# A change to a kernel

A Trainium2 kernel in Tile. Each change is traced through the code before it is run; then its result is given, and at the end why.

## The inputs

From the reference program:

~~~python
D_MODEL = 1024
BATCH = 1
SEQ = 512
DEPTH = 1
SSM_GROUP_CH = 16
SSM_WIDTH = D_MODEL // 2
SSM_GROUPS = SSM_WIDTH // SSM_GROUP_CH
SSM_STATE = 64
DT_MIN = 1e-3
DT_MAX = 1e-1
GMLP_WIDTH = D_MODEL // 2
GMLP_HEADS = 8
GMLP_HEAD_DIM = GMLP_WIDTH // GMLP_HEADS
CHUNK = 128
PROJ_WIDTH = SSM_WIDTH + 2 * GMLP_WIDTH + 2 * D_MODEL
N_EXPERTS = 32
TOP_K = 4
D_EXPERT = D_MODEL
SWIGLU_LIMIT = 7.0
SWIGLU_ALPHA = 1.702
ROUTE_BLOCK = 128
N_MOD = 6
EPS = 1e-6
kernel_name = 'hybrid_s5_gmlp_moe_block'
_first_inputs = setup_inputs
_narrow_inputs = setup_inputs
~~~

The reference program's inputs, by name, type and shape:

~~~text
x: float32 [1, 512, 1024]
c: float32 [1, 1024]
ada_w: float32 [1, 1024, 6144]
ada_b: float32 [1, 6144]
norm1_g: float32 [1, 1024]
w_in: float32 [1, 1024, 3584]
ssm_a_re: float32 [1, 32, 64]
ssm_a_im: float32 [1, 32, 64]
ssm_log_dt: float32 [1, 32]
ssm_b_re: float32 [1, 32, 64, 16]
ssm_b_im: float32 [1, 32, 64, 16]
ssm_c_re: float32 [1, 32, 16, 64]
ssm_c_im: float32 [1, 32, 16, 64]
ssm_d: float32 [1, 512]
ssm_glu_w: float32 [1, 512, 512]
ssm_glu_b: float32 [1, 512]
w_branch_a: float32 [1, 512, 1024]
gmlp_ln_g: float32 [1, 512]
gmlp_ln_b: float32 [1, 512]
gmlp_ws: float32 [1, 8, 128, 128]
gmlp_bs: float32 [1, 8, 128]
w_branch_b: float32 [1, 512, 1024]
w_out: float32 [1, 1024, 1024]
norm2_g: float32 [1, 1024]
router_w: float32 [1, 1024, 32]
router_b: float32 [1, 32]
moe_w_in: float32 [1, 32, 1024, 2048]
moe_b_in: float32 [1, 32, 2048]
moe_w_out: float32 [1, 32, 1024, 1024]
moe_b_out: float32 [1, 32, 1024]
final_g: float32 [1024]
~~~

## The kernel

This version passes the check below. Parts that the changes do not touch are left out, as marked.

~~~python
import math
from contextlib import ExitStack, nullcontext
import concourse.bass as bass
import concourse.tile as tile
from concourse import mybir
from concourse.bass import ds
from concourse._compat import with_exitstack
F32 = mybir.dt.float32
F32R = mybir.dt.float32r
BF16 = mybir.dt.bfloat16
I32 = mybir.dt.int32
U32 = mybir.dt.uint32
AF = mybir.ActivationFunctionType
OP = mybir.AluOpType
MAGIC = 12582912.0
TWO_PI_A = 6.28125
TWO_PI_B = 0.0019350051879882812
TWO_PI_C = 2.0 * math.pi - TWO_PI_A - TWO_PI_B
INV_TWO_PI = 1.0 / (2.0 * math.pi)
LN2_A = 0.693359375
LN2_B = math.log(2.0) - LN2_A
EPS = 1e-6
RSQRT_MAGIC = 1597463007.0
S, D = 512, 1024
NE, TOPK, DE = 32, 4, 1024
SLOT = 32
NBMAX = S // SLOT
LIMIT, ALPHA = 7.0, 1.702
def dap(src, offset, dims):
    return bass.AP(tensor=src.tensor, offset=src.offset + offset, ap=dims)
@with_exitstack
def tile_hybrid_block(ctx: ExitStack, tc: tile.TileContext, x, c, ada_w, ada_b, norm1_g, w_in,
# ... lines 33 to 37 left out
    v, sc, pe, gp = nc.vector, nc.scalar, nc.tensor, nc.gpsimd
    PS = bass.MemoryType.PSUM
    const = ctx.enter_context(tc.tile_pool(name="const", bufs=1))
    big = ctx.enter_context(tc.tile_pool(name="big", bufs=nh))
    dram = ctx.enter_context(tc.tile_pool(name="dram", bufs=1, space=bass.MemoryType.DRAM))
    front = ExitStack()
    sm = front.enter_context(tc.tile_pool(name="sm", bufs=1))
    sst = ExitStack()
    ssm = sst.enter_context(tc.tile_pool(name="ssm", bufs=1, side="right"))
    wst = ExitStack()
    wsp = wst.enter_context(tc.tile_pool(name="wsp", bufs=3))
    psg = front.enter_context(tc.tile_pool(name="psg", bufs=4, space=PS))
    psm = front.enter_context(tc.tile_pool(name="psm", bufs=4, space=PS))
    def H(shape, dt=F32, name="h"):
        return big.tile(shape, dt, tag="H", name=name)
    def G():
        return psg.tile([128, 512], F32, tag="g", name="g")
    def M():
        return psm.tile([128, 512], F32, tag="m", name="m")
    def dump(name, ap):
        if dbg is not None and name in dbg:
            gp.dma_start(dbg[name], ap)
    jp = sm.tile([128, 128], I32, name="jp")
    gp.iota(jp, pattern=[[1, 128]], base=0, channel_multiplier=-1)
    ident = const.tile([128, 128], F32, name="ident")
    v.tensor_scalar(ident, jp, 0.0, None, op0=OP.is_equal)
    halfpi = const.tile([128, 1], F32, name="halfpi")
    v.memset(halfpi, math.pi / 2)
    iota_c = sm.tile([128, 128], F32, name="iota_c")
    gp.iota(iota_c, pattern=[[1, 128]], base=0, channel_multiplier=0,
            allow_small_or_imprecise_dtypes=True)
    cR = sm.tile([8, 128], F32, name="cR")
    nc.sync.dma_start(cR, dap(c, 0, [[128, 8], [1, 128]]))
    def quarter_rows(src, offset, eng):
        t = wsp.tile([128, 256], F32, tag="rb", bufs=3, name="rb")
        for q in range(4):
            eng.dma_start(t[32 * q:32 * q + 32, :], dap(src, offset + 256 * q, [[0, 32], [1, 256]]))
        return t
# ... lines 76 to 78 left out
    def ada_load(vec):
        t = []
        for kk in range(4):
            w = H([128, 2, 1024], name="adaw")
            nc.sync.dma_start(w, dap(ada_w, 2 * kk * 128 * 6144 + vec * 1024,
                                     [[6144, 128], [128 * 6144, 2], [1, 1024]]))
            t.append(w)
        return t
# ... lines 87 to 102 left out
    def wload(src, width, k0, nk, col):
        w = H([128, nk, 512], name="wraw")
        nc.sync.dma_start(w, dap(src, k0 * 128 * width + col,
                                 [[width, 128], [128 * width, nk], [1, 512]]))
        return w
    def wloads(src, width, K, col):
        return [wload(src, width, k0, 4, col) for k0 in range(0, K, 4)]
    raw_in = [wloads(w_in, 3584, 8, 512 * g) for g in range(3)]
    rt = ssm.tile([128, 128], F32, name="rt")
    v.memset(rt, 0.0)
    sml = ssm.tile([128, 34], F32, name="sml")
# ... lines 114 to 123 left out
    def rsqrt_of(dst, ms, pool, n):
        t = pool.tile([128, n], F32, tag="rs_t", bufs=2, name="rs_t")
        u = pool.tile([128, n], F32, tag="rs_u", bufs=2, name="rs_u")
        v.tensor_scalar(t, ms, EPS, None, op0=OP.add)
        v.tensor_scalar(dst.bitcast(I32), t.bitcast(I32), -0.5, RSQRT_MAGIC, op0=OP.mult, op1=OP.add)
        for _ in range(3):
            v.tensor_mul(u, dst, dst)
            v.tensor_mul(u, u, t)
            v.tensor_scalar(u, u, -0.5, 1.5, op0=OP.mult, op1=OP.add)
            v.tensor_mul(dst, dst, u)
    ssq8, ssq = sm.tile([128, 2, 4], F32, name="ssq8"), sm.tile([128, 4], F32, name="ssq")
# ... lines 135 to 139 left out
    rstd1 = sm.tile([128, 4], F32, name="rstd1")
# ... lines 141 to 144 left out
    def split(dst_hi, dst_lo, src, lo=v):
        sc.activation(dst_hi, src, AF.Copy)
        lo.tensor_sub(dst_lo, src, dst_hi)
    def tt(shape, name):
        return ssm.tile([128] + list(shape), F32, name=name)
# ... lines 150 to 154 left out
    keep = sm.tile([128, 12], F32, name="keep")
# ... lines 156 to 172 left out
    ki = ssm.tile([128, 16], I32, name="ki")
# ... lines 174 to 179 left out
    def reduce_angle(dst, src, kt):
        v.tensor_scalar(kt, src, INV_TWO_PI, MAGIC, op0=OP.mult, op1=OP.add)
        v.tensor_scalar(kt, kt, MAGIC, None, op0=OP.subtract)
        v.scalar_tensor_tensor(dst, kt, -TWO_PI_A, src, op0=OP.mult, op1=OP.add)
        v.scalar_tensor_tensor(dst, kt, -TWO_PI_B, dst, op0=OP.mult, op1=OP.add)
        v.scalar_tensor_tensor(dst, kt, -TWO_PI_C, dst, op0=OP.mult, op1=OP.add)
        v.tensor_scalar(dst, dst, -math.pi, math.pi, op0=OP.max, op1=OP.min)
# ... lines 187 to 200 left out
    sc.activation(sh, r1, AF.Sin, scale=0.5)
    sc.activation(t2, r1, AF.Abs)
    sc.activation(cs, t2, AF.Sin, scale=-1.0, bias=halfpi)
    LB = tt([2, 4, 16], "LB")
    LC = tt([2, 4, 16], "LC")
# ... lines 206 to 209 left out
    def cmul(dr, di, ar, ai, br, bi, p, q):
        v.tensor_mul(p, ar, br)
        v.tensor_mul(q, ai, bi)
        v.tensor_sub(dr, p, q)
        v.tensor_mul(p, ar, bi)
        v.tensor_mul(q, ai, br)
        v.tensor_add(di, p, q)
# ... lines 217 to 239 left out
    CB = tt([2, 4, 16], "CB")
# ... lines 241 to 256 left out
    cT = sm.tile([128, 8], F32, name="cT")
    sc.activation(cT, cps[:, 0:8], AF.Silu)
    cTr = sm.tile([128, 8, 32], F32, name="cTr")
    v.tensor_copy(cTr, cT.unsqueeze(2).to_broadcast([128, 8, 32]))
    def ada_vec(vec, w):
        ps = M()
        for k in range(8):
            for q in range(4):
                pe.matmul(ps[32 * q:32 * q + 32, 0:256], cTr[:, k, :],
                          w[k // 2][:, k % 2, 256 * q:256 * q + 256], start=(k == 0), stop=(k == 7))
        return ps
    def to_cols(row, name):
        ps = M()
        for j in range(2):
            pe.transpose(ps[:, 128 * j:128 * j + 128], row[:, 128 * j:128 * j + 128], ident)
        col = sm.tile([128, 8], F32, name=name)
        v.tensor_copy(col.rearrange("p (q j) -> p q j", j=2),
                      ps[:, 0:256].rearrange("p (j q r) -> p q j r", j=2, q=4)[:, :, :, 0])
        return col
    with tc.high_priority():
        rv = wsp.tile([128, 512], F32, tag="t2", bufs=2, name="rv")[:, 0:256]
        ps = ada_vec(1, ada1)
        v.scalar_tensor_tensor(rv, ps[:, 0:256], 1.0, r_b1, op0=OP.add, op1=OP.add)
        rv1 = wsp.tile([128, 512], F32, tag="t2", bufs=2, name="rv")[:, 0:256]
        v.tensor_mul(rv1, rv, r_g1)
        a1 = to_cols(rv1, "a1")
        rv = wsp.tile([128, 512], F32, tag="t2", bufs=2, name="rv")[:, 0:256]
        ps = ada_vec(0, ada0)
# ... lines 285 to 288 left out
        for k in range(8):
# ... lines 290 to 293 left out
            h32 = wsp.tile([128, 512], F32, tag="t2", bufs=2, name="h32")
# ... lines 295 to 299 left out
    def product_steps(acts, channel_major, evac, raws, lo=v, stagger=0):
        K2 = len(acts) // 2
        ps = [G() for _ in range(4)]
        ws = []
        def step(kp, m):
            whi, wlo = ws[kp]
            ms = slice(128 * m, 128 * m + 128)
            for kk in range(2):
                k = 2 * kp + kk
                ahi, alo = acts[k]
                if channel_major:
                    trips = [(whi[:, kk, ms], ahi), (whi[:, kk, ms], alo), (wlo[:, kk, ms], ahi)]
                else:
                    trips = [(ahi[:, ms], whi[:, kk, :]), (ahi[:, ms], wlo[:, kk, :]),
                             (alo[:, ms], whi[:, kk, :])]
                for n, (l, r) in enumerate(trips):
                    pe.matmul(ps[m], l, r, start=(k == 0 and n == 0), stop=(k == 2 * K2 - 1 and n == 2))
        for kp in range(K2):
            raw = raws[kp // 2][:, 2 * (kp % 2):2 * (kp % 2) + 2, :]
            whi = wsp.tile([128, 2, 512], F32R, tag="whi", name="whi")
            wlo = wsp.tile([128, 2, 512], F32R, tag="wlo", name="wlo")
            split(whi, wlo, raw, lo)
            ws.append((whi, wlo))
            if kp < K2 - stagger:
                for m in range(4):
                    step(kp, m)
                    if kp == K2 - 1:
                        evac(m, ps[m])
                    elif stagger:
                        yield kp, m
                if not stagger:
                    yield kp, 3
        for m in range(4 if stagger else 0):
            for kp in range(K2 - stagger, K2):
                step(kp, m)
                if kp == K2 - 1:
                    evac(m, ps[m])
                yield kp, m
    def product(src, width, col, acts, channel_major, evac, raws=None, lo=v):
        for _ in product_steps(acts, channel_major, evac, raws or wloads(src, width, len(acts), col), lo):
            pass
    us = dram.tile([512, 4, 128], F32, name="us")
    zs = dram.tile([512, 4, 128], F32, name="zs")
    def evac_u(m, ps):
        t = wsp.tile([128, 4, 128], F32, tag="t2", bufs=2, name="uT")
        sc.activation(t, ps.rearrange("p (c t) -> p t c", t=4), AF.Copy)
        gp.dma_start(us[128 * m:128 * m + 128], t)
    product(w_in, 3584, 0, hT, True, evac_u, raws=raw_in[0])
    for a in range(2):
        ps = M()
# ... lines 350 to 353 left out
        for h in range(2):
            sc.activation(csel[64 * h:64 * h + 64, a], pv[64 * h:64 * h + 64, :, h, :], AF.Copy)
    def expand(dre, dim, coef, xre, xim, tmp, k0, neg):
        def cc(i):
            return coef[:, i, :, k0:k0 + 4].rearrange("p t k -> p k t").unsqueeze(3).to_broadcast([128, 4, 4, 16])
        def xx(a_):
            return a_[:, k0:k0 + 4].unsqueeze(2).to_broadcast([128, 4, 4, 16])
        re, im, p, q = [tmp[:, n].rearrange("p (k t h) -> p k t h", k=4, t=4) for n in range(4)]
        v.tensor_mul(p, cc(0), xx(xre))
        gp.tensor_mul(q, cc(1), xx(xim))
        v.tensor_sub(re, p, q)
        v.tensor_mul(p, cc(0), xx(xim))
        gp.tensor_mul(q, cc(1), xx(xre))
        if neg:
            v.scalar_tensor_tensor(im, p, -1.0, q, op0=OP.mult, op1=OP.subtract)
        else:
            v.tensor_add(im, p, q)
        for d, s_ in ((dre, re), (dim, im)):
            gp.memset(d, 0.0)
            for g in range(2):
                dv = d.rearrange("p k (t g h) -> p k t g h", t=4, g=2)
                sc.activation(dv[64 * g:64 * g + 64, :, :, g, :], s_[64 * g:64 * g + 64], AF.Copy)
    v.tensor_scalar(cneg, csel[:, 1], -1.0, None, op0=OP.mult)
    kps = psm.tile([128, 512], F32, tag="m", name="kps")
    BT = [H([128, 16, 128], name="BT") for _ in range(2)]
    for qd in range(4):
# ... lines 380 to 383 left out
        for j in range(4):
            pr = 4 * qd + j
            pe.matmul(kps[:, 16 * pr:16 * pr + 16], Be[0][:, j], csel[:, 0, pr], start=True, stop=False)
            pe.matmul(kps[:, 16 * pr:16 * pr + 16], Be[1][:, j], cneg[:, pr], start=False, stop=True)
        for a_ in range(2):
            ps = M()
            for j in range(4):
                pe.transpose(ps[:, 128 * j:128 * j + 128], Be[a_][:, j], ident)
            sc.activation(BT[a_][:, 4 * qd:4 * qd + 4].rearrange("p a b -> p (a b)"), ps, AF.Copy)
    pidx = ssm.tile([128, 4], F32, name="pidx")
    pi = sm.tile([128, 2], I32, name="pi")
# ... lines 395 to 399 left out
    for g in range(2):
        v.tensor_scalar(km[:, :, g], kps[:, 0:256].rearrange("p (k h) -> p k h", h=16),
                        pidx[:, g:g + 1], None, op0=OP.mult)
    v.tensor_mul(kd[96:128], ident[96:128, 96:128].unsqueeze(1).to_broadcast([32, 16, 32]),
                 d_c[96:128].unsqueeze(2).to_broadcast([32, 16, 32]))
    kmv = km.rearrange("p k g h -> p k (g h)")
    v.tensor_add(kmv[96:128], kmv[96:128], kd[96:128])
    IM = H([128, 16, 4, 32], name="IM")
# ... lines 408 to 410 left out
    CC = [H([128, 16, 128], name="CC") for _ in range(2)]
    for qd in range(4):
        ex = H([128, 2, 4, 256], name="ex")
        qs = slice(4 * qd, 4 * qd + 4)
        expand(CC[0][:, qs], CC[1][:, qs], LC, csel[:, 0], csel[:, 1], ex[:, 1], 4 * qd, True)
    ct, st = H([128, 16, 128], name="ct"), H([128, 16, 128], name="st")
    icb = iota_c.unsqueeze(1).to_broadcast([128, 16, 128])
    gp.tensor_mul(ct, ph.unsqueeze(2).to_broadcast([128, 16, 128]), icb)
    v.tensor_scalar(ct, ct, MAGIC, MAGIC, op0=OP.add, op1=OP.subtract)
    for pr in range(16):
        v.scalar_tensor_tensor(st[:, pr], iota_c, phh[:, pr:pr + 1], ct[:, pr], op0=OP.mult, op1=OP.subtract)
        v.scalar_tensor_tensor(st[:, pr], iota_c, phl[:, pr:pr + 1], st[:, pr], op0=OP.mult, op1=OP.add)
    v.tensor_scalar(st, st, -0.5, 0.5, op0=OP.max, op1=OP.min)
    sc.activation(ct, st, AF.Abs)
    sc.activation(ct, ct, AF.Sin, scale=-6.2831845, bias=halfpi)
    sc.activation(st, st, AF.Sin, scale=6.2831845)
    dump("IM", IM)
    dump("BT0", BT[0])
# ... lines 429 to 435 left out
    U = H([128, 16, 128], name="U")
# ... lines 437 to 440 left out
    for qd in range(4):
# ... lines 442 to 456 left out
        for a in range(2):
            for j in range(4):
                js = slice(128 * j, 128 * j + 128)
                v.tensor_tensor_scan(wk[:, 2 + a, js], e4[:, k0 + j:k0 + j + 1].to_broadcast([128, 128]),
                                     wk[:, a, js], 0.0, op0=OP.mult, op1=OP.add)
        ss = wsp.tile([128, 2, 4, 129], F32, tag="ss", bufs=1, name="ss")
        v.memset(ss[:, :, :, 0:1], 0.0)
# ... lines 464 to 473 left out
        ps = M()
# ... lines 475 to 493 left out
    sig = {}
    def gate(g, half, lo):
        sig[g, half] = t = H([128, 4, 512], name="sig")
        product(w_in, 3584, 1536 + 1024 * g + 512 * half, hT, True,
                lambda m, ps, t=t: sc.activation(t[:, m], ps, AF.Sigmoid), lo=lo)
    rows4 = dram.tile([4, 1024], F32, name="rows4")
    def ada_row(vec, r, col=None):
        rb_ = quarter_rows(ada_b, 1024 * vec, gp)
        ps = ada_vec(vec, ada_load(vec))
        rv = wsp.tile([128, 512], F32, tag="t2", bufs=2, name="rv")[:, 0:256]
        if vec == 4:
            g2_ = quarter_rows(norm2_g, 0, gp)
            v.scalar_tensor_tensor(rv, ps[:, 0:256], 1.0, rb_, op0=OP.add, op1=OP.add)
            v.tensor_mul(rv, rv, g2_)
        else:
            v.tensor_add(rv, ps[:, 0:256], rb_)
        gp.dma_start(dap(rows4, 1024 * r, [[256, 4], [1, 256]]), rv[0:128:32, :])
        return to_cols(rv, col) if col else None
    gate(0, 0, gp)
    gate(0, 1, gp)
# ... lines 514 to 518 left out
    for hh in range(2):
        ps = M()
        for j in range(4):
            pe.transpose(ps[:, 128 * j:128 * j + 128], wsr[:, 0, 4 * hh + j], ident)
        sc.activation(wsr[:, 1, 4 * hh:4 * hh + 4].rearrange("p a b -> p (a b)"), ps, AF.Copy)
    lnr = H([128, 2, 512], name="lnr")
    gp.dma_start(lnr[:, 0], dap(gmlp_ln_g, 0, [[0, 128], [1, 512]]))
    gp.dma_start(lnr[:, 1], dap(gmlp_ln_b, 0, [[0, 128], [1, 512]]))
    bst, mv = sm.tile([128, 4, 6], F32, name="bst"), sm.tile([128, 4, 2], F32, name="mv")
# ... lines 528 to 530 left out
    rstdv = sm.tile([128, 4], F32, name="rstdv")
    rsqrt_of(rstdv, mv[:, :, 1], sm, 4)
    for i in range(4):
        v.tensor_scalar(gv[:, i], gv[:, i], mv[:, i, 0:1], rstdv[:, i:i + 1], op0=OP.subtract, op1=OP.mult)
        v.tensor_mul(gv[:, i], gv[:, i], lnr[:, 0])
        v.tensor_add(gv[:, i], gv[:, i], lnr[:, 1])
    for hh in range(4):
        ps = M()
        for j in range(2):
            hd = 2 * hh + j
            hs = slice(64 * hd, 64 * hd + 64)
            o = ps[:, 256 * j:256 * j + 256].rearrange("p (n c) -> p n c", n=4)
            pe.matmul(o, wsr[:, 1, hd], gv[:, :, hs], start=True, stop=True)
            v.scalar_tensor_tensor(gu[:, :, hs], o, bs_c[:, hd:hd + 1], gu[:, :, hs], op0=OP.add, op1=OP.mult)
    umhi, umlo = H([128, 4, 512], F32R, name="umhi"), H([128, 4, 512], F32R, name="umlo")
    for k in range(4):
        ps = M()
# ... lines 548 to 557 left out
    raw_b.append(wloads(w_branch_b, 1024, 4, 512))
    for half in range(2):
        t = sig[1, half]
        product(w_branch_b, 1024, 512 * half, umT, True,
                lambda m, ps, t=t: v.tensor_mul(t[:, m], ps, t[:, m]), raws=raw_b[half])
    sst.close()
    mc = ctx.enter_context(tc.tile_pool(name="mc", bufs=1, side="right", reuse_waits="tile"))
# ... lines 565 to 572 left out
    bhl = H([128, 2, 768], F32R, name="bhl")
    sc.activation(bhl, braw, AF.Copy)
    v.tensor_sub(bhl[64:128], braw[64:128], bhl[64:128].bitcast(F32))
    qsel = mc.tile([128, 3, 128], F32, bufs=1, name="qsel")
    esel = mc.tile([128, 16], F32, bufs=1, name="esel")
# ... lines 578 to 596 left out
    def evac_glu(m, ps):
        t = wsp.tile([128, 512], F32, tag="t2", bufs=2, name="gs")
        sc.activation(t, ps, AF.Sigmoid, bias=glu_bc[:, m:m + 1])
        v.tensor_mul(zt[:, m], t, zt[:, m])
        split(ahi[:, m], alo[:, m], zt[:, m])
    ada_row(5, 3)
    raw_a = [wloads(w_branch_a, 1024, 4, 512 * half) for half in range(2)]
    raw_o = [wloads(w_out, 1024, 8, 512 * half) for half in range(2)]
    g1 = H([128, 1024], name="g1")
    gp.dma_start(g1, dap(rows4, 0, [[0, 128], [1, 1024]]))
    for half in range(2):
        for t in raw_o[half]:
            gp.tensor_mul(t, t, g1[:, 512 * half:512 * half + 512].unsqueeze(1).to_broadcast([128, 4, 512]))
    product(ssm_glu_w, 512, 0, [(zhi[:, k], zlo[:, k]) for k in range(4)], True, evac_glu, raws=raw_g)
    mhi = [H([128, 4, 512], F32R, name="mhi") for _ in range(2)]
    mlo = [H([128, 4, 512], F32R, name="mlo") for _ in range(2)]
    aT = [(ahi[:, k], alo[:, k]) for k in range(4)]
    for half in range(2):
        def evac_a(m, ps, half=half):
            t = sig[0, half][:, m]
            tv = t.rearrange("p (c t) -> p c t", t=4)
            v.tensor_mul(tv, ps.rearrange("p (t c) -> p c t", t=4), tv)
            mm = wsp.tile([128, 512], F32, tag="t2", bufs=2, name="mm")
            v.tensor_add(mm, t, sig[1, half][:, m])
            split(mhi[half][:, m], mlo[half][:, m], mm)
            if half == 0 and m == 0:
                dump("m0", mm)
        product(w_branch_a, 1024, 512 * half, aT, True, evac_a, raws=raw_a[half])
    mT = [(mhi[k // 4][:, k % 4], mlo[k // 4][:, k % 4]) for k in range(8)]
    W = {}
    def weight_loads():
        for e in range(n_exp):
            W[e] = ([], [])
            for k in range(8):
                t = H([128, 2, 1024], name="wi")
                nc.sync.dma_start(t, dap(moe_w_in, (e * 1024 + 128 * k) * 2048, [[2048, 128], [1, 2048]]))
                W[e][0].append(t)
                yield
            for k in range(4):
                t = H([128, 2, 1024], name="wo")
                nc.sync.dma_start(t, dap(moe_w_out, (e * 1024 + 256 * k) * 1024,
                                         [[1024, 128], [128 * 1024, 2], [1, 1024]]))
                W[e][1].append(t)
                yield
    loads, loaded = weight_loads(), [0]
    def prefetch(upto_):
        while loaded[0] < upto_ and next(loads, 1) is None:
            loaded[0] += 1
    bc = H([128, 2, 1024], name="bc")
    for r in range(2):
        gp.dma_start(bc[:, r], dap(rows4, 1024 * (r + 1), [[0, 128], [1, 1024]]))
    g2row, sh2row = bc[:, 0], bc[:, 1]
    x2 = []
    for i in range(2):
        t = H([128, 2, 1024], name="x2")
        gp.dma_start(t, dap(x, i * 256 * 1024, [[1024, 128], [128 * 1024, 2], [1, 1024]]))
        x2.append(t)
    gate2q = mc.tile([128, 256], F32, bufs=1, name="gate2q")
    gate2h = mc.tile([128, 512], F32, bufs=1, name="gate2h")
# ... lines 656 to 659 left out
    acc = dram.tile([S + 64, 1024], F32, name="acc")
    hrow = dram.tile([S, 1024], F32, name="hrow")
    acc4, acc2 = acc.rearrange("t (q d) -> (t q) d", q=4), acc.rearrange("t (q d) -> (t q) d", q=2)
    hrow4, hrow2 = hrow.rearrange("t (q d) -> (t q) d", q=4), hrow.rearrange("t (q d) -> (t q) d", q=2)
    rx, oh = H([128, 2048], name="rx"), H([128, 16, 128], name="oh")
    rv = rx[:, 0:1024].rearrange("p (a n e) -> p a n e", n=2, e=32)
    rep32 = [rx[:, 1024 + 128 * j:1152 + 128 * j] for j in range(4)]
    rw = rx[:, 1536:1792].rearrange("p (k e) -> p k e", k=8)
    iota_r, zrow = rx[:, 1792:1920], oh.rearrange("p a b -> p (a b)")[:, 0:512]
    gp.memset(zrow, 0.0)
    gp.dma_start(dap(acc, S * 1024, [[512, 128], [1, 512]]), zrow)
    gp.dma_start(rw, dap(router_w, 0, [[32, 128], [128 * 32, 8], [1, 32]]))
    rb = oh.rearrange("p a b -> p (a b)")[0:1, 640:672]
    gp.dma_start(rb, dap(router_b, 0, [[0, 1], [1, 32]]))
    one_row = oh.rearrange("p a b -> p (a b)")[0:1, 512:640]
    v.memset(one_row, 1.0)
    cps = M()
# ... lines 677 to 682 left out
    v.tensor_copy(lbias, cps[:, 0:32])
    v.tensor_mul(rw, rw, g2c.unsqueeze(2).to_broadcast([128, 8, 32]))
    tri = sm.tile([128, 128], BF16, name="tri")
    v.tensor_scalar(tri, jp, 0.0, None, op0=OP.is_gt)
    ones = sm.tile([128, 128], BF16, name="ones")
    v.memset(ones, 1.0)
    pidf = sm.tile([128, 3], F32, name="pidf")
    pii = sm.tile([128, 2], I32, name="pii")
    v.tensor_scalar(pii[:, 0:1], pi[:, 0:1], 5, None, op0=OP.arith_shift_right)
    v.tensor_scalar(pii[:, 1:2], pi[:, 0:1], 6, None, op0=OP.arith_shift_right)
    v.tensor_copy(pidf[:, 0:1], pi[:, 0:1])
    v.tensor_copy(pidf[:, 1:3], pii)
    ptok, pq, pj2 = [pidf[:, n:n + 1] for n in range(3)]
    offs = mc.tile([128, 4], F32, name="offs")
    v.tensor_scalar(offs[:, 0:1], pq, -4.0, None, op0=OP.add)
    v.tensor_sub(offs[:, 1:2], ptok, pq)
    v.tensor_scalar(offs[:, 1:2], offs[:, 1:2], float(4 * S + 4), None, op0=OP.add)
    v.tensor_scalar(offs[:, 2:3], pj2, -2.0, None, op0=OP.add)
    v.tensor_sub(offs[:, 3:4], ptok, pj2)
    v.tensor_scalar(offs[:, 3:4], offs[:, 3:4], float(2 * S + 2), None, op0=OP.add)
    rep64 = sm.tile([128, 128], F32, name="rep64")
    gp.iota(iota_r, pattern=[[0, 2], [1, 64]], base=0, channel_multiplier=0,
            allow_small_or_imprecise_dtypes=True)
    v.tensor_scalar(rep64, iota_r, ptok, None, op0=OP.is_equal)
    gp.iota(iota_r, pattern=[[0, 4], [1, 32]], base=0, channel_multiplier=0,
            allow_small_or_imprecise_dtypes=True)
    for j in range(4):
        v.tensor_scalar(rep32[j], iota_r, 32.0 * j, ptok, op0=OP.add, op1=OP.is_equal)
    tok4 = sm.tile([128, 4], F32, name="tok4")
    for i in range(4):
        v.tensor_scalar(tok4[:, i:i + 1], ptok, float(128 * i + 1), None, op0=OP.add)
    h2s = [H([128, 2, 1024], name="h2") for _ in range(2)]
    hx = wsp.tile([128, 2, 4, 129], F32, tag="ss", bufs=1, name="hx").rearrange("p a b c -> p (a b c)")
    ssq2, rstd2 = sm.tile([128, 2, 4], F32, name="ssq2"), sm.tile([128, 4], F32, name="rstd2")
    lg = sm.tile([128, 4, 32], F32, name="lg")
    m8, i8 = sm.tile([128, 4, 8], F32, name="m8"), sm.tile([128, 4, 8], U32, name="i8")
    idf, wts, wsum = [sm.tile([128, 4, n], F32, name=m) for n, m in ((4, "idf"), (4, "wts"), (1, "wsum"))]
    msk = sm.tile([128, 4, 32], BF16, name="msk")
    pos = mc.tile([128, 16], F32, name="pos")
    i32 = iota_c[:, 0:32].unsqueeze(1).to_broadcast([128, 4, 32])
    sc.activation(wsum[:, 0], iota_c[:, 0:1], AF.Exp)
    iota_l = mc.tile([128, 128], F32, name="iota_l")
    gp.tensor_copy(iota_l, iota_c)
    def transposes(i, j):
        xx = x2[i // 2][:, i % 2, 512 * j:512 * j + 512]
        ps = M()
        for k in range(4):
            pe.transpose(ps[:, 128 * k:128 * k + 128], xx[:, 128 * k:128 * k + 128], ident)
        xT = wsp.tile([128, 512], F32, tag="t2", bufs=2, name="xT")
        sc.activation(xT, ps, AF.Copy)
        sc.activation(hx[:, 0:512], xx, AF.Square, scale=1.0 / 32.0, accum_out=ssq2[:, j, i:i + 1])
        return xT
    def logits(i, j, xT):
        ps = M()
        for k in range(4):
            pe.matmul(ps[:, 0:32], xT[:, 128 * k:128 * k + 128], rw[:, 4 * j + k], start=(k == 0), stop=(k == 3))
        if j == 0:
            sc.activation(lg[:, i], ps[:, 0:32], AF.Copy)
        else:
            choose(i, ps[:, 0:32])
    def add_x(half):
        def f(m, ps):
            xx = x2[m // 2][:, m % 2]
            hs = slice(512 * half, 512 * half + 512)
            v.tensor_add(xx[:, hs], ps, xx[:, hs])
            if half:
                prefetch(pf[m])
                gp.dma_start(acc[128 * m:128 * m + 128], xx)
        return f
    mks = [None] * 4
    def choose(i, lps):
        xx, y = x2[i // 2][:, i % 2], rstd2[:, i:i + 1]
        t, u = [sm.tile([128, 1], F32, tag=n, bufs=2, name=n) for n in ("rs1", "rs2")]
        v.tensor_scalar(t, ssq2[:, 0, i:i + 1], ssq2[:, 1, i:i + 1], EPS, op0=OP.add, op1=OP.add)
        v.tensor_scalar(y.bitcast(I32), t.bitcast(I32), -0.5, RSQRT_MAGIC, op0=OP.mult, op1=OP.add)
        v.tensor_scalar(t, t, -0.5, None, op0=OP.mult)
        for _ in range(3):
            v.tensor_scalar(u, y, y, t, op0=OP.mult, op1=OP.mult)
            v.scalar_tensor_tensor(y, u, 1.5, y, op0=OP.add, op1=OP.mult)
        v.tensor_add(lg[:, i], lps, lg[:, i])
        v.scalar_tensor_tensor(lg[:, i], lg[:, i], y, lbias, op0=OP.mult, op1=OP.add)
        v.max(m8[:, i], lg[:, i])
        v.max_index(i8[:, i], m8[:, i], lg[:, i])
        v.tensor_copy(idf[:, i], i8[:, i, 0:4])
        mk = mks[i] = hx[:, 512 + 128 * i:640 + 128 * i].rearrange("p (a b) -> p a b", a=4)
        v.tensor_tensor(mk, idf[:, i].unsqueeze(2).to_broadcast([128, 4, 32]), i32, op=OP.is_equal)
        with nc.allow_low_precision("sums of four zeros or ones"):
            v.reduce_sum(msk[:, i], mk.rearrange("p k e -> p e k"), axis=mybir.AxisListType.X)
        h2 = h2s[i // 2][:, i % 2]
        if i < 3:
            sc.activation(h2, xx, AF.Copy, scale=y)
            gp.tensor_mul(h2, h2, g2row)
            gp.tensor_add(h2, h2, sh2row)
            gp.dma_start(hrow[128 * i:128 * i + 128], h2)
    def positions(i):
        mk, ns = mks[i], slice(4 * i, 4 * i + 4)
        pps = M()
        pe.matmul(pps[:, 0:32], tri, msk[:, i], start=True, stop=(i == 0))
        for j in range(i):
            pe.matmul(pps[:, 0:32], ones, msk[:, j], start=False, stop=(j == i - 1))
        pr = rv[:, ns, 0]
        v.tensor_mul(pr, mk, pps[:, 0:32].unsqueeze(1).to_broadcast([128, 4, 32]))
        v.reduce_sum(pos[:, ns], pr, axis=mybir.AxisListType.X)
        v.tensor_sub(wts[:, i], m8[:, i, 0:4], m8[:, i, 0:1].to_broadcast([128, 4]))
        sc.activation(wts[:, i], wts[:, i], AF.Exp)
        v.reduce_sum(wsum[:, i], wts[:, i], axis=mybir.AxisListType.X)
        v.reciprocal(wsum[:, i], wsum[:, i])
        v.tensor_scalar(wts[:, i], wts[:, i], wsum[:, i], None, op0=OP.mult)
        v.tensor_scalar(rv[:, ns, 0], mk, tok4[:, i:i + 1], None, op0=OP.mult)
        v.tensor_mul(rv[:, ns, 1], mk, wts[:, i].unsqueeze(2).to_broadcast([128, 4, 32]))
        one_hots(0, i)
        if i == 3:
            xx, y, h2 = x2[1][:, 1], rstd2[:, 3:4], h2s[1][:, 1]
            for j in range(2):
                js = slice(512 * j, 512 * j + 512)
                v.scalar_tensor_tensor(h2[:, js], xx[:, js], y, g2row[:, js], op0=OP.mult, op1=OP.mult)
                v.tensor_add(h2[:, js], h2[:, js], sh2row[:, js])
            gp.dma_start(hrow[128 * i:128 * i + 128], h2)
    def one_hots(ch, i):
        for n in range(4 * i, 4 * i + 4):
            v.tensor_scalar(oh[:, n], iota_l, float(128 * ch), pos[:, n:n + 1], op0=OP.add, op1=OP.is_equal)
    product(None, 0, 0, mT, False, add_x(0), raws=raw_o[0])
    with tc.manual_schedule(engines={mybir.EngineType.PE}):
        xT = {}
        for kp, m in product_steps(mT, False, add_x(1), raw_o[1], stagger=3):
            if kp == 0:
                xT[m, 0] = transposes(m, 0)
                if m:
                    logits(m - 1, 0, xT[m - 1, 0])
            elif kp == 1 and m == 0:
                logits(3, 0, xT[3, 0])
            elif kp == 1 and m == 3:
                positions(0)
            elif kp == 2 and m:
                xT[m - 1, 1] = transposes(m - 1, 1)
            elif kp == 3 and m:
                logits(m - 1, 1, xT[m - 1, 1])
        positions(1)
        xT[3, 1] = transposes(3, 1)
        logits(3, 1, xT[3, 1])
        positions(2)
        positions(3)
    wst.close()
    rt = ctx.enter_context(tc.tile_pool(name="rt", bufs=1, side="right", reuse_waits="tile"))
    tab0 = rt.tile([128, 32, 3, 3], I32, name="tab0")
    tab4 = rt.tile([128, 32, 1, 3], I32, name="tab4")
    tabl = dram.tile([NBMAX, 128, 96], I32, name="tabl")
    nbt = rt.tile([1, 33], I32, name="nbt")
    nbf = sm.tile([1, 33], F32, name="nbf")
    cps = M()
    for j in range(4):
        pe.matmul(cps[:, 0:32], ones, msk[:, j], start=(j == 0), stop=(j == 3))
    v.tensor_scalar(nbf[:, 0:32], cps[0:1, 0:32], 1.0 / SLOT, (SLOT - 1) / (2.0 * SLOT), op0=OP.mult, op1=OP.add)
    v.tensor_scalar(nbf[:, 0:32], nbf[:, 0:32], MAGIC, MAGIC, op0=OP.add, op1=OP.subtract)
    v.reduce_max(nbf[:, 32:33], nbf[:, 0:32], axis=mybir.AxisListType.X)
    v.tensor_copy(nbt, nbf)
    def slots(ch, ps_, tile_):
        t = ps_()
        for i in range(4):
            if ch:
                one_hots(ch, i)
            for n in range(4 * i, 4 * i + 4):
                pe.matmul(t[:, 0:64], oh[:, n], rv[:, n].rearrange("p a e -> p (a e)"), start=(n == 0), stop=(n == 15))
        r = tile_("slt")
        sc.activation(r, t[:, 0:64], AF.Copy)
        return r
    def front_tile(n):
        return sm.tile([128, 64], F32, name=n) if n == "slt" else sm.tile([128, 128], F32, name=n)
    def tables(r, reps, tab, halves, ps_, tile_):
        N = len(reps)
        ps = ps_()
        for n, rep in enumerate(reps):
            pe.matmul(ps[:, 64 * n:64 * n + 64], rep, r, start=True, stop=True)
        pv = ps[:, 0:64 * N].rearrange("p (n v e) -> p n v e", n=N, v=2)
        iv, em = [tile_(n).rearrange("p (n e) -> p n e", e=32)[:, 0:N] for n in ("iv", "em")]
        tv = tab.rearrange("p e n w -> p n e w")
        parts = ([(slice(0, 1), 2.0, 2)] if halves else []) + [(slice(int(halves), N), 4.0, 0)]
        v.tensor_scalar(em, pv[:, :, 0], 0.0, None, op0=OP.is_equal)
        for sl, mul, o in parts:
            v.tensor_scalar(iv[:, sl], pv[:, sl, 0], mul, offs[:, o:o + 1], op0=OP.mult, op1=OP.add)
        v.scalar_tensor_tensor(tv[:, :, :, 0], em, 8192.0, iv, op0=OP.mult, op1=OP.add)
        for sl, mul, o in parts:
            v.scalar_tensor_tensor(tv[:, sl, :, 1], em[:, sl], offs[:, o + 1:o + 2], iv[:, sl], op0=OP.mult, op1=OP.add)
        sc.activation(tv[:, :, :, 2].bitcast(F32), pv[:, :, 1], AF.Copy)
    xab = [rt.tile([128, 512], F32, name=f"xab{a}") for a in range(3)]
    xcd = [[rt.tile([128, 256], F32, name=f"xcd{a}{b}") for b in range(3)] for a in range(3)]
# ... lines 869 to 875 left out
    mo = ctx.enter_context(tc.tile_pool(name="mo", bufs=2, reuse_waits="tile"))
    pab = ctx.enter_context(tc.tile_pool(name="pab", bufs=1, space=PS, reuse_waits="tile"))
    pcd = ctx.enter_context(tc.tile_pool(name="pcd", bufs=3, space=PS, reuse_waits="tile"))
    pst = ctx.enter_context(tc.tile_pool(name="pst", bufs=2, space=PS, reuse_waits="tile"))
    def mo_tile(n):
        if n == "slt":
            return mo.tile([128, 512], F32, tag="xab", bufs=2, name=n)[:, 0:64]
        return mo.tile([128, 256], F32, tag={"iv": "g", "em": "u"}[n], bufs=1, name=n)[:, 0:128]
    def PT():
        return pst.tile([128, 512], F32, tag="pt", name="pt")
    def gather(dst, rows_, idx, n):
        gp.indirect_dma_start(out=dst, out_offset=None, in_=rows_,
                              in_offset=bass.IndirectOffsetOnAxis(ap=idx, axis=0),
                              bounds_check=n * S - 1, oob_is_err=False)
    nbs = {}
    def gather_all(e, b=0, end=3):
        if b == 0:
            nbs[e] = nc.values_load(nbt[0:1, e:e + 1], min_val=0, max_val=NBMAX)
            gather(xab[e % 3], hrow2, tab0[:, e, 0, 0:1], 2)
        else:
            gather(xcd[e % 3][b - 1], hrow4, rows_of(e)[b - 1][:, 0:1], 4)
        if b < end:
            with tc.If(nbs[e] > b + 2):
                gather_all(e, b + 1, end)
    def rows_of(e):
        return [tab0[:, e, 1], tab0[:, e, 2], tab4[:, e, 0]]
    def transposed(src, n, tag, bufs):
        ps = PT()
        for j in range(n):
            pe.transpose(ps[:, 128 * j:128 * j + 128], src[:, 128 * j:128 * j + 128], ident)
        t = mo.tile([128, 128 * n], F32, tag=tag, bufs=bufs, name=tag)
        sc.activation(t, ps[:, 0:128 * n], AF.Copy)
        return t.rearrange("p (a b) -> p a b", a=n)
    def swiglu(p, act_tag, act_bufs):
        g, u, sg = [mo.tile([128, 256], F32, tag=t, bufs=1, name=t) for t in ("g", "u", "s")]
        act = mo.tile([128, 256], F32, tag=act_tag, bufs=act_bufs, name="act")
        v.tensor_scalar(g, p[:, 0:256], LIMIT, None, op0=OP.min)
        sc.activation(sg, g, AF.Sigmoid, scale=ALPHA)
        v.tensor_scalar(u, p[:, 256:512], -LIMIT, LIMIT, op0=OP.max, op1=OP.min)
        v.tensor_mul(g, g, sg)
        v.scalar_tensor_tensor(act, u, 1.0, g, op0=OP.add, op1=OP.mult)
        return act
    def biased(o, s_, n, cols_, first=True):
        return pe.matmul(o, s_, bhl[:, n, cols_], start=first, stop=False)
    def ab_up(xT, wi, sel, n):
        p = [pab.tile([128, 512], F32, tag=f"pu{u}", name="pu") for u in range(2)]
        for u in range(2):
            biased(p[u], sel[:, 1 + u], n, slice(0, 512))
        for k, u in [(k, u) for k in range(4) for u in range(2)] + [(k, u) for u in range(2) for k in range(4, 8)]:
            for g in range(2):
                pe.matmul(p[u][64 * g:64 * g + 64, :].rearrange("p (a b) -> p a b", a=2),
                          xT[:, k % 4, 64 * (k // 4):64 * (k // 4) + 64],
                          wi[k][:, :, 512 * g + 256 * u:512 * g + 256 * u + 256], start=False, stop=(k == 7))
        return p
    def ab_down(p, aT, j, wo, ks):
        for k in ks:
            for g in range(2):
                pe.matmul(p[64 * g:64 * g + 64, :], aT[:, k % 2, 16 * (k - k % 4):16 * (k - k % 4) + 64],
                          wo[k // 2 + j][:, k % 2, 512 * g:512 * g + 512], start=False, stop=(j == 1 and k == 5))
    def PC():
        return pcd.tile([128, 512], F32, tag="pc", name="pc")
    def c_up(xT, wi, sel, n, out=("actc", 3)):
        p = PC()
        biased(p, sel[:, 0], n, slice(0, 512))
        for k in range(8):
            for g in range(4):
                pe.matmul(p[32 * g:32 * g + 32, :].rearrange("p (a b) -> p a b", a=2),
                          xT[:, k % 2, 32 * (k // 2):32 * (k // 2) + 32], wi[k][:, :, 256 * g:256 * g + 256],
                          start=False, stop=(k == 7))
        return swiglu(p, *out)
    def c_down(aT, wo, sel, n, row):
        p = PC()
        biased(p[:, 0:256], sel[:, 0], n, slice(512, 768))
        for k in range(8):
            for g in range(4):
                pe.matmul(p[32 * g:32 * g + 32, 0:256], aT[:, k % 2, 32 * (k // 2):32 * (k // 2) + 32],
                          wo[k // 2][:, k % 2, 256 * g:256 * g + 256], start=False, stop=(k == 7))
        y = mo.tile([128, 256], F32, tag="yc", bufs=2, name="yc")
        v.scalar_tensor_tensor(y, p[:, 0:256], row[:, 2:3].bitcast(F32), gate2q, op0=OP.mult, op1=OP.mult)
        give(y, acc4, row[:, 1:2])
    def give(y, rows_, icol):
        gp.indirect_dma_start(out=rows_, out_offset=bass.IndirectOffsetOnAxis(ap=icol, axis=0),
                              in_=y, in_offset=None, compute_op=OP.add)
    def late_cols(e, ib):
        t = mo.tile([128, 3], I32, tag="lc", bufs=1, name="lc")
        gp.dma_start(t, tabl[ds(ib, 1), :, 3 * e:3 * e + 3].rearrange("o p w -> (o p) w"))
        return t
    late = dram.tile([NBMAX, 128, 256], F32, name="late")
    def of(ib):
        return late[ds(ib, 1)].rearrange("o p d -> (o p) d")
    gather_all(0, end=2)
    def later_tables(ch):
        t = mo.tile([128, 512], F32, tag="yab", bufs=1, name="tl").bitcast(I32)[:, 0:384]
        tn = t.rearrange("p (n e w) -> p e n w", n=4, w=3)
        tables(slots(ch, PT, mo_tile), rep32, tn, False, PT, mo_tile)
        if ch == 1:
            v.tensor_copy(tab4, tn[:, :, 0:1])
        gp.dma_start(tabl[4 * ch:4 * ch + 4].rearrange("n p f -> p n f"), t.rearrange("p (n f) -> p n f", n=4))
    later_tables(1)
    with tc.If(nc.values_load(nbt[0:1, 32:33], min_val=0, max_val=NBMAX) > 8):
        for ch in (2, 3):
            later_tables(ch)
    with tc.If(nbs[0] > 4):
        gather_all(0, 3)
    gather_all(1)
    prefetch(24)
    def expert(e, xT, sel):
# ... lines 983 to 987 left out
        def x_of(b):
            return transposed(x_[b], 2, "xc", 2)
        def up(b):
            act[b] = c_up(x_of(b), wi, sel, n)
        def down(b):
            c_down(transposed(act[b], 2, "ac", 2), wo, sel, n, rows_[b])
        def up_late():
            with tc.For_i(5, nb, 1) as ib:
                gather(x_[2], hrow4, late_cols(e, ib)[:, 0:1], 4)
                gp.dma_start(of(ib), c_up(x_of(2), wi, sel, n, ("yc", 2)))
        def down_late():
            with tc.For_i(5, nb, 1) as ib:
                al = mo.tile([128, 256], F32, tag="yc", bufs=2, name="al")
                gp.dma_start(al, of(ib))
                c_down(transposed(al, 2, "ac", 2), wo, sel, n, late_cols(e, ib))
        def more(f, late_f, b=0):
            with tc.If(nb > b + 2):
                if b < 3:
                    f(b)
                    more(f, late_f, b + 1)
                else:
                    late_f()
        more(up, up_late)
        p = ab_up(xT, wi, sel, n)
        ab = [swiglu(t, "act", 2) for t in p]
        nxt = start(e + 1) if e + 1 < n_exp else None
        aT0 = transposed(ab[0], 2, "aab", 2)
        more(down, down_late)
        pd = pab.tile([128, 512], F32, tag="pd", name="pd")
        for u in range(2):
            biased(pd[:, 256 * u:256 * u + 256], sel[:, 1 + u], n, slice(512, 768), u == 0)
        ab_down(pd, aT0, 0, wo, (0, 1))
        aT1 = transposed(ab[1], 2, "aab", 2)
        ab_down(pd, aT0, 0, wo, (4, 5))
        ab_down(pd, aT1, 1, wo, (0, 1, 4, 5))
        yo = mo.tile([128, 512], F32, tag="yab", bufs=1, name="yab")
# ... lines 1024 to 1028 left out
    def start(e):
        xT = transposed(xab[e % 3], 4, "xab", 2)
        sel = mo.tile([128, 3, 128], F32R, tag="sel", bufs=2, name="sel")
        v.tensor_scalar(sel, qsel, esel[:, e % 16:e % 16 + 1], None, op0=OP.mult)
        return xT, sel
    with tc.manual_schedule(engines={mybir.EngineType.PE}):
        s_ = start(0)
        for e in range(n_exp):
            s_ = expert(e, *s_)
    fg = H([128, 1024], name="fg")
    nc.sync.dma_start(fg, dap(final_g, 0, [[0, 128], [1, 1024]]))
    fs, fr = mo.tile([128, 4], F32, bufs=1, name="fs"), mo.tile([128, 4], F32, bufs=1, name="fr")
    for i in range(4):
        t = H([128, 2, 1024], name="fin")
        nc.sync.dma_start(t[:, 0], acc[128 * i:128 * i + 128])
        sc.activation(t[:, 1], t[:, 0], AF.Square, scale=1.0 / 32.0, accum_out=fs[:, i:i + 1])
        rsqrt_of(fr[:, i:i + 1], fs[:, i:i + 1], mo, 1)
        v.scalar_tensor_tensor(t[:, 1], t[:, 0], fr[:, i:i + 1], fg, op0=OP.mult, op1=OP.mult)
        nc.sync.dma_start(dap(out, i * 128 * 1024, [[1024, 128], [1, 1024]]), t[:, 1])
_INS = ['x', 'c', 'ada_w', 'ada_b', 'norm1_g', 'w_in', 'ssm_a_re', 'ssm_a_im', 'ssm_log_dt',
        'ssm_b_re', 'ssm_b_im', 'ssm_c_re', 'ssm_c_im', 'ssm_d', 'ssm_glu_w', 'ssm_glu_b',
# ... lines 1050 to 1052 left out
def kernel(**inputs):
# ... lines 1054 to 1058 left out
    for name in _INS:
        a = np.ascontiguousarray(inputs[name])
        arrays[f"in_{name}"] = a
        args.append(nc.dram_tensor(f"in_{name}", a.shape, mybir.dt.from_np(a.dtype),
                                   kind="ExternalInput").ap())
    args.append(nc.dram_tensor("out", (1, S, D), F32, kind="ExternalOutput").ap())
    with tile.TileContext(nc) as tc:
        tile_hybrid_block(tc, *args)
    r = run_bass_kernel_spmd(nc, [arrays], core_ids=[0])
    return r.results[0]["out"]
~~~

## The check

Each version is built for the chip and then run in the instruction-level simulator with its race detector on. The run must end, and the outputs must be finite and agree with the reference within bounds. A version can fail by a data race, a semaphore race, a deadlock, NaN or inf, wrong values, a read of memory that it has not written, or a refusal by the build. The simulator fills memory that was never written with NaN and refuses most reads of bytes that still belong to an earlier tile. Tile gives a tile its slot at its first write; tiles of one tag take their slots in the order in which the code first writes them, while other ready work may be reordered; a deadlock over slots is found when the kernel is built. The race detector takes semaphore waits and drains, with what follows from them, as order. Queue order serves between TensorE's matmuls and transposes, except in the row-tile case below; on another engine it does not order a compute instruction's write after an earlier compute instruction's read, whatever the distance. It also counts as data races, when nothing orders them, two engines on one PSUM bank and 32-partition quadrant, reads included; two matmuls from different row tiles of one tiling mode into one bank and quadrant; and two Pool instructions in which different Q7 cores both read or both write the same 16 partitions, the cores being counted from each operand's start partition. A wait on an engine's compute instruction covers its earlier compute instructions. Most reads of SBUF or PSUM bytes last written under another tensor's name are refused, padding included.

## Change 1, to the kernel above

~~~diff
--- before.py
+++ after.py
@@ -708,6 +708,8 @@
             allow_small_or_imprecise_dtypes=True)
     for j in range(4):
         v.tensor_scalar(rep32[j], iota_r, 32.0 * j, ptok, op0=OP.add, op1=OP.is_equal)
+    one_col = sm.tile([128, 1], F32, name="one_col")
+    v.memset(one_col, 1.0)
     tok4 = sm.tile([128, 4], F32, name="tok4")
     for i in range(4):
         v.tensor_scalar(tok4[:, i:i + 1], ptok, float(128 * i + 1), None, op0=OP.add)
@@ -730,7 +732,6 @@
             pe.transpose(ps[:, 128 * k:128 * k + 128], xx[:, 128 * k:128 * k + 128], ident)
         xT = wsp.tile([128, 512], F32, tag="t2", bufs=2, name="xT")
         sc.activation(xT, ps, AF.Copy)
-        sc.activation(hx[:, 0:512], xx, AF.Square, scale=1.0 / 32.0, accum_out=ssq2[:, j, i:i + 1])
         return xT
     def logits(i, j, xT):
         ps = M()
@@ -738,20 +739,19 @@
             pe.matmul(ps[:, 0:32], xT[:, 128 * k:128 * k + 128], rw[:, 4 * j + k], start=(k == 0), stop=(k == 3))
         if j == 0:
             sc.activation(lg[:, i], ps[:, 0:32], AF.Copy)
-        else:
-            choose(i, ps[:, 0:32])
+        return ps[:, 0:32]
     def add_x(half):
         def f(m, ps):
             xx = x2[m // 2][:, m % 2]
             hs = slice(512 * half, 512 * half + 512)
             v.tensor_add(xx[:, hs], ps, xx[:, hs])
+            sc.activation(hx[:, 0:512], xx[:, hs], AF.Square, scale=1.0 / 32.0, accum_out=ssq2[:, half, m:m + 1])
             if half:
+                nc.sync.dma_start(acc[128 * m:128 * m + 128], xx)
                 prefetch(pf[m])
-                gp.dma_start(acc[128 * m:128 * m + 128], xx)
         return f
-    mks = [None] * 4
-    def choose(i, lps):
-        xx, y = x2[i // 2][:, i % 2], rstd2[:, i:i + 1]
+    def norm(i):
+        y = rstd2[:, i:i + 1]
         t, u = [sm.tile([128, 1], F32, tag=n, bufs=2, name=n) for n in ("rs1", "rs2")]
         v.tensor_scalar(t, ssq2[:, 0, i:i + 1], ssq2[:, 1, i:i + 1], EPS, op0=OP.add, op1=OP.add)
         v.tensor_scalar(y.bitcast(I32), t.bitcast(I32), -0.5, RSQRT_MAGIC, op0=OP.mult, op1=OP.add)
@@ -759,51 +759,58 @@
         for _ in range(3):
             v.tensor_scalar(u, y, y, t, op0=OP.mult, op1=OP.mult)
             v.scalar_tensor_tensor(y, u, 1.5, y, op0=OP.add, op1=OP.mult)
+    mks = [hx[:, 512 + 128 * i:640 + 128 * i].rearrange("p (a b) -> p a b", a=4) for i in range(4)]
+    def choose(i, lps):
+        y, mk, ns = rstd2[:, i:i + 1], mks[i], slice(4 * i, 4 * i + 4)
         v.tensor_add(lg[:, i], lps, lg[:, i])
         v.scalar_tensor_tensor(lg[:, i], lg[:, i], y, lbias, op0=OP.mult, op1=OP.add)
         v.max(m8[:, i], lg[:, i])
         v.max_index(i8[:, i], m8[:, i], lg[:, i])
         v.tensor_copy(idf[:, i], i8[:, i, 0:4])
-        mk = mks[i] = hx[:, 512 + 128 * i:640 + 128 * i].rearrange("p (a b) -> p a b", a=4)
         v.tensor_tensor(mk, idf[:, i].unsqueeze(2).to_broadcast([128, 4, 32]), i32, op=OP.is_equal)
         with nc.allow_low_precision("sums of four zeros or ones"):
             v.reduce_sum(msk[:, i], mk.rearrange("p k e -> p e k"), axis=mybir.AxisListType.X)
-        h2 = h2s[i // 2][:, i % 2]
+        v.tensor_sub(wts[:, i], m8[:, i, 0:4], m8[:, i, 0:1].to_broadcast([128, 4]))
+        sc.activation(wts[:, i], wts[:, i], AF.Exp, accum_out=wsum[:, i])
+        sc.activation(rv[:, ns, 0], mk, AF.Copy, scale=tok4[:, i:i + 1])
+    def rows(i):
+        xx, y, h2 = x2[i // 2][:, i % 2], rstd2[:, i:i + 1], h2s[i // 2][:, i % 2]
         if i < 3:
             sc.activation(h2, xx, AF.Copy, scale=y)
             gp.tensor_mul(h2, h2, g2row)
             gp.tensor_add(h2, h2, sh2row)
-            gp.dma_start(hrow[128 * i:128 * i + 128], h2)
+        else:
+            for j in range(2):
+                js = slice(512 * j, 512 * j + 512)
+                v.scalar_tensor_tensor(h2[:, js], xx[:, js], y, g2row[:, js], op0=OP.mult, op1=OP.mult)
+                v.tensor_add(h2[:, js], h2[:, js], sh2row[:, js])
+        gp.dma_start(hrow[128 * i:128 * i + 128], h2)
     def positions(i):
         mk, ns = mks[i], slice(4 * i, 4 * i + 4)
         pps = M()
         pe.matmul(pps[:, 0:32], tri, msk[:, i], start=True, stop=(i == 0))
         for j in range(i):
             pe.matmul(pps[:, 0:32], ones, msk[:, j], start=False, stop=(j == i - 1))
-        pr = rv[:, ns, 0]
-        v.tensor_mul(pr, mk, pps[:, 0:32].unsqueeze(1).to_broadcast([128, 4, 32]))
-        v.reduce_sum(pos[:, ns], pr, axis=mybir.AxisListType.X)
-        v.tensor_sub(wts[:, i], m8[:, i, 0:4], m8[:, i, 0:1].to_broadcast([128, 4]))
-        sc.activation(wts[:, i], wts[:, i], AF.Exp)
-        v.reduce_sum(wsum[:, i], wts[:, i], axis=mybir.AxisListType.X)
+        v.tensor_mul(rv[:, ns, 1], mk, pps[:, 0:32].unsqueeze(1).to_broadcast([128, 4, 32]))
+        v.reduce_sum(pos[:, ns], rv[:, ns, 1], axis=mybir.AxisListType.X)
+        if i < 3:
+            for n in range(4 * i, 4 * i + 4):
+                sc.activation(oh[:, n], iota_l, AF.Abs, bias=pos[:, n:n + 1], scale=-1.0)
+                sc.activation(oh[:, n], oh[:, n], AF.Relu, bias=one_col, scale=-1.0)
         v.reciprocal(wsum[:, i], wsum[:, i])
         v.tensor_scalar(wts[:, i], wts[:, i], wsum[:, i], None, op0=OP.mult)
-        v.tensor_scalar(rv[:, ns, 0], mk, tok4[:, i:i + 1], None, op0=OP.mult)
         v.tensor_mul(rv[:, ns, 1], mk, wts[:, i].unsqueeze(2).to_broadcast([128, 4, 32]))
-        one_hots(0, i)
         if i == 3:
-            xx, y, h2 = x2[1][:, 1], rstd2[:, 3:4], h2s[1][:, 1]
-            for j in range(2):
-                js = slice(512 * j, 512 * j + 512)
-                v.scalar_tensor_tensor(h2[:, js], xx[:, js], y, g2row[:, js], op0=OP.mult, op1=OP.mult)
-                v.tensor_add(h2[:, js], h2[:, js], sh2row[:, js])
-            gp.dma_start(hrow[128 * i:128 * i + 128], h2)
+            one_hots(0, i)
     def one_hots(ch, i):
         for n in range(4 * i, 4 * i + 4):
             v.tensor_scalar(oh[:, n], iota_l, float(128 * ch), pos[:, n:n + 1], op0=OP.add, op1=OP.is_equal)
+    def spread(t, i):
+        for n in range(4 * i, 4 * i + 4):
+            pe.matmul(t[:, 0:64], oh[:, n], rv[:, n].rearrange("p a e -> p (a e)"), start=(n == 0), stop=(n == 15))
     product(None, 0, 0, mT, False, add_x(0), raws=raw_o[0])
-    with tc.manual_schedule(engines={mybir.EngineType.PE}):
-        xT = {}
+    with tc.manual_schedule(engines={mybir.EngineType.PE, mybir.EngineType.DVE}):
+        xT, lps = {}, {}
         for kp, m in product_steps(mT, False, add_x(1), raw_o[1], stagger=3):
             if kp == 0:
                 xT[m, 0] = transposes(m, 0)
@@ -812,16 +819,29 @@
             elif kp == 1 and m == 0:
                 logits(3, 0, xT[3, 0])
             elif kp == 1 and m == 3:
+                norm(2)
                 positions(0)
             elif kp == 2 and m:
                 xT[m - 1, 1] = transposes(m - 1, 1)
             elif kp == 3 and m:
-                logits(m - 1, 1, xT[m - 1, 1])
+                lps = logits(m - 1, 1, xT[m - 1, 1])
+                if m < 3:
+                    norm(m - 1)
+                choose(m - 1, lps)
+                rows(m - 1)
         positions(1)
         xT[3, 1] = transposes(3, 1)
-        logits(3, 1, xT[3, 1])
+        slot_ps = psg.tile([128, 512], F32, tag="g", name="slot_ps")
+        spread(slot_ps, 0)
+        lps = logits(3, 1, xT[3, 1])
+        norm(3)
+        choose(3, lps)
+        spread(slot_ps, 1)
         positions(2)
+        spread(slot_ps, 2)
         positions(3)
+        rows(3)
+        spread(slot_ps, 3)
     wst.close()
     rt = ctx.enter_context(tc.tile_pool(name="rt", bufs=1, side="right", reuse_waits="tile"))
     tab0 = rt.tile([128, 32, 3, 3], I32, name="tab0")
@@ -837,12 +857,10 @@
     v.reduce_max(nbf[:, 32:33], nbf[:, 0:32], axis=mybir.AxisListType.X)
     v.tensor_copy(nbt, nbf)
     def slots(ch, ps_, tile_):
-        t = ps_()
-        for i in range(4):
-            if ch:
-                one_hots(ch, i)
-            for n in range(4 * i, 4 * i + 4):
-                pe.matmul(t[:, 0:64], oh[:, n], rv[:, n].rearrange("p a e -> p (a e)"), start=(n == 0), stop=(n == 15))
+        t = ps_() if ch else slot_ps
+        for i in range(4 if ch else 0):
+            one_hots(ch, i)
+            spread(t, i)
         r = tile_("slt")
         sc.activation(r, t[:, 0:64], AF.Copy)
         return r
~~~

### Trace

1. Hunks in diff order.
   - `one_col`: a new [128,1] F32 tile in `sm`, memset to 1.0.
   - `transposes`: loses its Square into `hx[:, 0:512]` and `ssq2`.
   - `logits`: returns its PSUM slice and no longer calls `choose`.
   - `add_x`: gains the Square, and the `acc` store moves from Pool to SP, ahead of `prefetch`.
   - `choose`: is split into `norm`, `choose` and `rows`. `mks` becomes a list of views of `hx`. Exp gets `accum_out=wsum`. The token half of `rv` is written on ScalarE.
   - `positions`: scratch moves to `rv[:, ns, 1]`, and `oh` for i<3 comes from Abs and Relu.
   - `spread`: new, writing `slot_ps` (tag "g").
   - Schedule: DVE joins PE in the manual order. `slots(0)` only reads `slot_ps`.

2. `one_col` is written by `v.memset(one_col, 1.0)` before any `positions` call, and is used as a [128,1] bias. The growth is one padded small tile. Both questions are answered by the added lines.

3. Generator order: K2 = 4 and stagger = 3, so `kp < 1` holds for kp = 0 only. The sequence is split 0; steps (0,0) to (0,3), each with a yield; splits 1, 2, 3; then for each m steps (1,m), (2,m), (3,m), with `evac(m, ps[m])` before the yield of (3,m). Split 3 is the fourth `whi` on three slots. It needs the first one released, and step (0,3), its last reader, comes earlier in code. An in-order DVE can therefore wait there without holding back PE work that it needs.

4. Is each `ssq2` half written before its `norm`? Half 0 is written by the four evacs of the preceding product. Half 1 of m is written at (3,m).
   - m=1: evac(1), then `norm(0)`, `choose(0)`, `rows(0)`; evac(0) was at (3,0).
   - m=2: `norm(1)`, after evac(1).
   - (1,3): `norm(2)`, after evac(2) at (3,2).
   - m=3: `if m < 3` skips the norm, and `choose(2)` uses the rstd from (1,3).
   - After the loop: `norm(3)`, after evac(3).

   Every row of `rstd2` is thus written once and before use. The Square reads `xx[:, hs]` after the add of that same half, so the sums are the former ones.

5. `hx` is created before the product of `add_x(0)`, so the earlier first use finds the name bound. Its row is 2·4·129 = 1032 elements. The Square scratch is 0..511, and `mks[3]` ends at 512+384+128 = 1024. They are disjoint, and in bounds. Each mask is written by `v.tensor_tensor(mk, ...)` before its reads in `choose` and `positions`. All these reads precede `wst.close()`.

6. Does the ScalarE write to `rv[:, ns, 0]` get clobbered? Formerly `pr` used that half as scratch. Now `positions` writes `mk * pps` into half 1, reduces it to `pos`, and then overwrites half 1 with `mk * wts`. Half 0 keeps mask × token. `spread` reads both halves after that. For i=0: choose at (3,1), positions at (1,3), spread after the loop. For i=3: choose, positions, rows, spread, in that order. The values are those of the removed `tensor_scalar`.

7. `wsum`: the dummy Exp wrote column 0 earlier. If the accumulator carried over, row 0 would be wrong. The existing Square calls use the same `accum_out` form once per column and expect one sum. The Trainium skill describes the output as results added along the free dim. In the final loop `fs` columns are likewise single sums. The in-place Exp over [128,4] yields the sum of four, as `reduce_sum` did; the reciprocal on DVE follows in `positions`.

8. One-hots by ScalarE: Abs(pos − iota), then Relu(1 − that). With pos = 5: column 5 gives 0 then 1; columns 4 and 6 give 1 then 0; column 127 gives 122 then Relu(−121) = 0. A pos of 130 leaves a distance of at least 3, hence all zeros, as equality gave for ch = 0. `pos` is a sum of integer counts, so no fraction arises. Bias as a [128,1] pointer and a scale constant are the operands the Trainium skill gives ACTIVATE in "ScalarE: Activation LUTs", with relu and abs in every set. `oh[:, 0:4]` formerly held `zrow`, which a DMA reads; that is the same tile, so Tile orders the overwrite after the DMA.

9. `slot_ps` is a fifth "g" tile on four slots. Its first write is `spread(slot_ps, 0)`, after all four evacs; the slot frees with evac(0)'s DVE read. Sixteen matmuls run over columns 0:64, with start at n = 0 and stop at n = 15. Other matmuls come between them, but into "m" tiles in other banks, and a `first_mm` clears bits only in the bank it writes, as the Trainium skill's PSUM page says. So the partial sum is not cleared. All are full 128-row matmuls, and PE order is kept by the manual schedule. The unseen lines 869 to 875 hold the call of `slots(0)` and are not judged here.

10. PSUM "m" slots: at the second pass the order is T(0,1), L(0,1), T(1,1), L(1,1), P0, T(2,1), L(2,1), P1, T(3,1), L(3,1), P2, P3. P3 may reuse the slot of P1, whose reader is the DVE product in `positions(1)`. L(3,1) may reuse T(2,1)'s, read by a ScalarE copy. P2 may reuse that of L(2,1), read in `choose(2)`. Each reader is earlier in code.

11. Could ordering DVE close a cycle with PE? Dependencies checked above all point backwards in code. `positions(2)` waits on `msk` 0..2, all set by (3,3). `xT` on two "t2" slots: T(3,1) needs xT[1,1], last read by L(1,1) at (3,2). `rs1`/`rs2` tiles are consumed within their own `norm`. There is no forward edge.

12. H slots: do `h2s` and the prefetched weights swap places? Before: prefetch(0), prefetch(1), h2s[0] in choose(0), prefetch(2), prefetch(3), h2s[1] in choose(2). Now `rows(0)` and `rows(2)` sit at the same points after evac(1) and evac(3). The order of first writes is unchanged. The `acc` store now precedes that same m's loads in code, though SP is not in the manual order and the scheduler may reorder them; in code the stores of later m do follow loads of earlier m.

13. `acc` order: SP writes rows, Pool later accumulates into them. Both go through the tile `acc`, so Tile's tracked dependency inserts a completion wait across queues. Rows S and beyond come from the zero store and do not overlap.

14. Weighing: the riskiest new access is PE's reading of ScalarE-written `oh` and `rv` into the long-lived `slot_ps`. It is closed by `spread` following `positions` of the same i, and by the bank of its own. The SP store beside prefetches is second, with part of its count unseen. No fault was followed to an end, so the forecast is that the version passes.

Verdict before the run: it passes the check (chance of passing: 82 in 100).

### Result

The version passed the check.

## Why change 1 passed

A near version read memory that it had not written, or went out of bounds:

~~~text
RuntimeError: Attempt to read data for sbuf tensor ssq2_2682 (id: 304) accessed memory that's uninitialized
~~~

From that version to this one:

~~~diff
--- before.py
+++ after.py
@@ -733,5 +733,4 @@
         xT = wsp.tile([128, 512], F32, tag="t2", bufs=2, name="xT")
         sc.activation(xT, ps, AF.Copy)
-        sc.activation(hx[:, 0:512], xx, AF.Square, scale=1.0 / 32.0, accum_out=ssq2[:, j, i:i + 1])
         return xT
     def logits(i, j, xT):
@@ -747,4 +746,5 @@
             hs = slice(512 * half, 512 * half + 512)
             v.tensor_add(xx[:, hs], ps, xx[:, hs])
+            sc.activation(hx[:, 0:512], xx[:, hs], AF.Square, scale=1.0 / 32.0, accum_out=ssq2[:, half, m:m + 1])
             if half:
                 nc.sync.dma_start(acc[128 * m:128 * m + 128], xx)
~~~

The fragile place is the early `norm(2)`. It is called at the yield (1,3), and its first instruction adds `ssq2[:, 0, i:i + 1]` and `ssq2[:, 1, i:i + 1]`. The steps run (1,m), (2,m), (3,m) for each m, so `evac(2)` at (3,2) comes before (1,3). In the passing version `add_x` holds the Square with `accum_out=ssq2[:, half, m:m + 1]`, so half 1 of column 2 is already written in code order, and Tile makes the DVE read wait for that write.

In the near version the Square stood in `transposes`. Half 1 of column 2 was then written by `transposes(2, 1)`, called at the yield (2,3), after (1,3). `norm(2)` came first in code, so Tile had no write to order it after. The message names `ssq2` as uninitialized; it does not name the reader, but in the printed code only `norm` reads `ssq2`, and `norm(2)` is the only call that precedes its write. The others were safe: `transposes(0, 1)` at (2,1) precedes `norm(0)` at (3,1), `transposes(1, 1)` at (2,2) precedes `norm(1)` at (3,2), and `transposes(3, 1)` precedes `norm(3)`.

The call order comes from the code, the tracking of read-after-write from Tile, and the refusal of unwritten bytes from the message.

The trace in hindsight. Step 4 decided it: it places `norm(2)` "after evac(2) at (3,2)", and here evac(2) holds the Square, as it does not in the near version.

One phrase in step 4 is false: "Every row of `rstd2` is thus written once". Each column is written four times inside its `norm`, by the bitcast seed and three Newton updates; the order claimed still holds. Recounted, the order of writes and readers in steps 10 and 11 and the bounds in step 5 agree with the code.

Step 9's place for the call of `slots(0)` is a guess about left-out lines, and step 12 leaned on the left-out `pf`. The pass settles that the slots do not deadlock, which the build would have found, and, in the simulator, that `wsum` with `accum_out` gives right values after the dummy Exp. It settles nothing about a chip.

To carry over. When a reader is moved earlier in a hand-ordered schedule, as `norm(2)` is here, list the yield at which each of its operands is written and check that every one precedes it in code, since Tile can make a read wait only for a write that the code has already issued.
